# A change to a kernel

A Trainium2 kernel in raw Bass. Each change is traced through the code before it is run; then its result is given, and at the end why.

## The inputs

From the reference program:

~~~python
D_MODEL = 1024
BATCH = 1
SEQ = 256
DEPTH = 2
N_EVEN = (DEPTH + 1) // 2
N_ODD = DEPTH // 2
DEEPNORM_ALPHA = (2 * DEPTH) ** 0.25
DEEPNORM_BETA = (8 * DEPTH) ** -0.25
LN_EPS = 1e-5
RMS_EPS = 1e-6
SWA_HEADS = 8
SWA_KV_HEADS = 2
SWA_HEAD_DIM = 64
SWA_WINDOW = 128
SWA_BLOCK = 128
ROPE_DIM = SWA_HEAD_DIM // 4
ROPE_THETA = 500000.0
DN_HEADS = 4
DN_HEAD_DIM = 128
DN_CONV = 4
DN_CHUNK = 64
DN_QKV = 3 * DN_HEADS * DN_HEAD_DIM
EVEN_SPLITS = (SWA_HEADS * SWA_HEAD_DIM, SWA_KV_HEADS * SWA_HEAD_DIM, SWA_KV_HEADS * SWA_HEAD_DIM,
               DN_HEADS * DN_HEAD_DIM, DN_HEADS * DN_HEAD_DIM, DN_HEADS * DN_HEAD_DIM,
               DN_HEADS * DN_HEAD_DIM, DN_HEADS, DN_HEADS)
EVEN_PROJ = sum(EVEN_SPLITS)
MIX_WIDTH = SWA_HEADS * SWA_HEAD_DIM + DN_HEADS * DN_HEAD_DIM
SSM_D_INNER = 2 * D_MODEL
SSM_HEAD_DIM = 64
SSM_HEADS = SSM_D_INNER // SSM_HEAD_DIM
SSM_GROUPS = 4
SSM_STATE = 128
SSM_CONV = 4
SSM_CHUNK = 128
FFN_DIM = 2816
N_EXPERTS = 8
~~~

The reference program's inputs, by name, type and shape:

~~~text
x: float32 [1, 256, 1024]
ln_g: float32 [2, 2, 1024]
ln_b: float32 [2, 2, 1024]
even_w_in: float32 [1, 1024, 2824]
swa_sinks: float32 [1, 8]
dn_conv_w: float32 [1, 4, 1536]
dn_a_log: float32 [1, 4]
dn_dt_bias: float32 [1, 4]
dn_norm_w: float32 [1, 128]
even_w_out: float32 [1, 1024, 1024]
ssm_w_in: float32 [1, 1024, 5152]
ssm_conv_w: float32 [1, 4, 3072]
ssm_conv_b: float32 [1, 3072]
ssm_dt_bias: float32 [1, 32]
ssm_a_log: float32 [1, 32]
ssm_d: float32 [1, 32]
ssm_norm_w: float32 [1, 2048]
ssm_w_out: float32 [1, 2048, 1024]
ffn_w_gate: float32 [1, 1024, 2816]
ffn_w_up: float32 [1, 1024, 2816]
ffn_w_down: float32 [1, 2816, 1024]
moe_w_router: float32 [1, 1024, 8]
moe_b_router: float32 [1, 8]
moe_w_gate: float32 [1, 8, 1024, 3584]
moe_w_up: float32 [1, 8, 1024, 3584]
moe_w_down: float32 [1, 8, 3584, 1024]
~~~

## The kernel

This version passes the check below. Parts that the changes do not touch are left out, as marked.

~~~python
from contextlib import ExitStack
import numpy as np
import concourse.bass as bass
from concourse import mybir
ALU = mybir.AluOpType
ACT = mybir.ActivationFunctionType
F32 = mybir.dt.float32
BF16 = mybir.dt.bfloat16
F32R = mybir.dt.float32r
I32 = mybir.dt.int32
U32 = mybir.dt.uint32
AX = mybir.AxisListType.X
P = 128
SEQ = 256
TT = SEQ // P
D = 1024
KD = D // P
DEPTH = 2
ALPHA = (2 * DEPTH) ** 0.25
# ... lines 20 to 32 left out
SI = 2048
SH, SD, SG, SN = 32, 64, 4, 128
NX = SI // P
NXBC = NX + 2 * SG
# ... lines 37 to 49 left out
CUT = 3
RAW_D = 6
PPU = 2
PPE = 3 * ESTEPS * PPU
CUT_E = 4
assert PPE % RAW == 0 and 2 * PPE % CUT_E == 0
START = 2 * PPU
HEAD_STEPS = 4
STEADY = []
for _j in range(1, ESTEPS):
    STEADY += [(_j, 0), (_j, 1), (_j - 1, 2)]
LINKED = STEADY + [(ESTEPS, 0), (ESTEPS, 1), (ESTEPS - 1, 2)]
LONE = STEADY + [(ESTEPS - 1, 2)]
HEAD_END = START + 3 * PPU * HEAD_STEPS
N_GATE, N_KV, N_Q = 0, 8, 10
N_DN = (2, 3, 4, 5, 6, 7)
N0 = N_Q + 2
assert N0 % RAW_D == 0 and N0 % CUT == 0
N1 = N0 + 3 * FSTEPS
PROJ = []
for _g in range(NX // 4):
    PROJ += [(0, 3 * _g), (0, 3 * _g + 1), (1, 2 * _g), (0, 3 * _g + 2), (1, 2 * _g + 1)]
assert len(PROJ) == (NXBC + NX) // 2 and sum(1 - k for k, _ in PROJ) == NXBC // 2
# ... lines 73 to 79 stand in the diff
    return START + PPU * (LINKED if linked else LONE).index((step, what))
def stretch_end(linked):
    return START + PPU * len(LINKED if linked else LONE)
SCATTER_AT = [START + 5, START + 9, START + 15, START + 21]
PLACE_G = START + 29
PLACE_GATHER = START + 33
C_ID, C_TRI, C_TRIS = 0, P, 2 * P
C_LVL = 3 * P
C_AM = C_LVL + LEVELS * P
C_COS = C_AM + 2 * P
C_SIN = C_COS + TT * HALF
C_IOTA = C_SIN + TT * HALF
C_I8 = C_IOTA + P
C_W = C_I8 + E
def shape_constants():
    c = np.zeros((P, C_W), np.float32)
    r = np.arange(P)
    c[:, C_ID:C_ID + P] = np.eye(P)
    c[:, C_TRI:C_TRI + P] = r[:, None] <= r[None, :]
    c[:, C_TRIS:C_TRIS + P] = r[:, None] < r[None, :]
    for lv in range(LEVELS):
        b = 1 << lv
        same = (r[:, None] // (2 * b)) == (r[None, :] // (2 * b))
# ... lines 103 to 116 left out
def build(nc, dram, out, limit=99):
    with ExitStack() as ctx:
# ... lines 119 to 121 left out
        def sem(name):
            if name not in sems:
                sems[name] = ctx.enter_context(nc.semaphore(name))
            return sems[name]
        ps = ctx.enter_context(nc.psum_tensor("ps", [P, 8, 512], F32))
# ... lines 127 to 130 left out
        ones = sb("ones", [P])
        x_tok = sb("x_tok", [TT, D])
# ... lines 133 to 138 left out
        w_dt = sb("w_dt", [KD, SH])
# ... lines 140 to 144 left out
        ssm_al = sb("ssm_al", [SH])
        ssm_dtb = sb("ssm_dtb", [SH])
        ssm_db = sb("ssm_db", [SH])
        dcol = sb("dcol", [NX])
# ... lines 149 to 156 left out
            arena = early.enter_context(nc.sbuf_tensor("arena", [P, 27200], F32))
# ... lines 158 to 168 left out
        with ExitStack() as late:
            y_hi = late.enter_context(nc.sbuf_tensor("y_hi", [P, NX, SEQ], F32R))
# ... lines 171 to 191 left out
        tri = const[:, C_TRI:C_TRI + P]
# ... lines 193 to 195 left out
        def ssm_tap(k, j):
            return pcol[:, k * NXBC + j:k * NXBC + j + 1]
# ... lines 198 to 201 left out
        def ssm_cb(j):
            return pcol[:, P + CONV * NDN + NX + j:P + CONV * NDN + NX + j + 1]
# ... lines 204 to 279 left out
        xdec = take(SI)
        Btok = take(SG * SN)
        state = take(SI)
# ... lines 283 to 285 left out
        xbcT = take(NXBC, SEQ, at=CUT_END)
        zT = take(NX, SEQ)
        er = take(2, 512)
        yo = take(2, 512)
        ysq = [raw[:, RAW - 1, 0:1024], raw[:, RAW - 1, 1024:2048]] + [
            xbcT[:, NX + SG * i:NX + SG * i + SG, :].rearrange("p k t -> p (k t)") for i in range(2)]
# ... lines 292 to 295 left out
        sz = take(TT, SH)
        sdt = take(TT, SH)
        saz = take(TT, SH)
        se2 = take(TT, SH)
        dA = take(TT, SH)
        sea = take(SH)
        nacs = take(TT, SH)
        sdd = take(SH)
        sdec = take(SH)
        ymean = take(TT * SG)
        yrn = take(TT * SG)
        def y_bank(g):
            return 4 - 4 * (g % 2)
        def out_c(n):
            return (n - N2) % CUT
        def bc(ap, n):
            return ap.unsqueeze(2).to_broadcast([P, ap.shape[1], n])
        def over_heads(ap, n):
            return ap.unsqueeze(1).to_broadcast([P, n, ap.shape[1]])
# ... lines 315 to 335 left out
        def raw_before(i):
            return 16 * len(range(i, NPRE, RAW_D)) if i < RAW_D else 0
        block = ctx.enter_context(nc.Block())
        @block.sync
        def _(sp):
            sp.dma_start(x_tok[:, 0, :], dram["x"][0, 0:P, :]).then_inc(sem("x_loaded"), 16)
# ... lines 342 to 356 left out
            sp.sem_inc(d_lo_made, RAW_D)
            for n in range(N0):
                piece(n, n % RAW_D, pieces0[n])
                if n == RAW_D - 1:
# ... lines 361 to 363 left out
            sp.wait_ge(d_lo_made, RAW_D + N0)
# ... lines 365 to 379 left out
            piece(N1 - 1, (N1 - 1) % RAW_D, d_piece(FSTEPS - 1))
            if limit < 3:
                return
            for m, (kind, pair) in enumerate(PROJ):
                n = N1 + m
                piece(n, n % RAW_D, cols(w_in1, (SI if kind == 0 else 0) + 2 * P * pair, 2 * P))
            for i in range(N_OUT):
                n = N2 + i
                piece(n, n % RAW_D, rows(w_out1, 2 * i, 2))
# ... lines 389 to 391 left out
            for i in range(RAW):
                if i < RAW_D:
                    sp.wait_ge(d_lo_made, RAW_D + (NPRE - 1 - (NPRE - 1 - i) % RAW_D) + 1)
# ... lines 395 to 440 left out
        def _(pool):
            pool.memset(ones[:, :], 1.0).then_inc(sem("pool_set"), 1)
# ... lines 443 to 454 left out
            small(prow_b[CONV * NDN:CONV * NDN + NX, :], dram["ssm_norm_w"][0].rearrange("(j p) -> j p", p=P))
            small(prow_b[CONV * NDN + NX:CONV * NDN + NX + NXBC, :], dram["ssm_conv_b"][0].rearrange("(j p) -> j p", p=P))
            small(prow_a[0:CONV * NXBC, :], dram["ssm_conv_w"][0].rearrange("k (j p) -> (k j) p", p=P))
# ... lines 458 to 464 left out
            pool.wait_ge(d_lo_made, RAW_D + CUT)
            small(w_dt[:, :, :], cols(w_in1, SI + NXBC * P, SH), "params_loaded")
            small(ssm_al[:, :], row("ssm_a_log", 0), "params_loaded")
            small(ssm_dtb[:, :], row("ssm_dt_bias", 0), "params_loaded")
            small(ssm_db[:, :], row("ssm_d", 0), "params_loaded")
            small(w_rt[:, :, :], cols(dram["moe_w_router"][0], 0, E), "params_loaded")
            small(brt[:, :], row("moe_b_router", 0), "params_loaded")
            def join(n):
                pool.wait_ge(sem("xT_lo_made"), 4 * (n + 1))
                pool.tensor_tensor(xT[:, :, :], xT_hi[:, :, :].bitcast(F32), xT_lo[:, :, :].bitcast(F32), ALU.add
                                   ).then_inc(sem("xT_joined"), 1)
            join(0)
            for n in range(2 * DEPTH):
# ... lines 478 to 482 left out
                if n == 1 and limit > 3:
                    join(2)
                    pool.wait_ge(sem("y_mean"), 1)
                    pool.tensor_tensor(yrn[:, :], ymean[:, :], nhalf[:, 0:1].to_broadcast([P, TT * SG]), ALU.pow).then_inc(sem("y_rn"), 1)
        @block.scalar
        def _(act):
            act.dma_start(const[:, 0:P], dram["shape_consts"][:, 0:P]).then_inc(sem("x_loaded"), 16)
            act.dma_start(x_tok[:, 1, :], dram["x"][0, P:2 * P, :]).then_inc(sem("x_loaded"), 16)
# ... lines 491 to 494 left out
            def turn_high(n):
                for b in range(4):
                    t, q = b // 2, b % 2
                    act.wait_ge(sem("x_turned"), 4 * n + b + 1)
                    act.copy(xT_hi[:, 4 * q:4 * q + 4, t * P:(t + 1) * P], ps[:, b, :].rearrange("p (k t) -> p k t", k=4)
                             ).then_inc(sem("xT_hi_made"), 1)
            def dense_high(n, i, c, rounds):
                act.wait_ge(raw_loaded[i], 16 * rounds)
                act.wait_ge(d_piece_used, n + 1)
                size = piece_size(n)
                act.copy(w_hi[:, c, 0:size], raw[:, i, 0:size]).then_inc(sem("dense_hi_made"), 1)
            def turn_copies(n, quarters):
                for b in quarters:
                    t, q = b // 2, b % 2
                    act.wait_ge(sem("x_turned"), 4 * n + b + 1)
                    act.copy(xT[:, 4 * q:4 * q + 4, t * P:(t + 1) * P], ps[:, b, :].rearrange("p (k t) -> p k t", k=4)
                             ).then_inc(sem("xT_copied"), 1)
            act_step = [0]
            def link(ins):
                act_step[0] += 1
                ins.then_inc(sem("act_step"), 1)
                act.wait_ge(sem("act_step"), act_step[0])
            turn_high(0)
            for n in range(CUT):
                dense_high(n, n, n, 1)
# ... lines 520 to 522 left out
            for m in range(N_KV):
                n = m + CUT
                dense_high(n, n % RAW_D, n % CUT, n // RAW_D + 1)
# ... lines 526 to 533 left out
            act.activation(eadn[:, :], dn_al[:, :], ACT.Exp).then_inc(sem("dn_eb"), 1)
            act.wait_ge(sem("dn_z"), 1)
            act.activation(adn[:, :, :], adn[:, :, :], ACT.Exp, scale=-1.0).then_inc(sem("dn_e1"), 1)
            act.activation(ebdn[:, :, :], ba[:, :, 0:DH], ACT.Exp, scale=-1.0).then_inc(sem("dn_eb"), 1)
            act.wait_ge(sem("dn_e1"), 1)
            act.activation(e2dn[:, :, :], adn[:, :, :], ACT.Ln, bias=1.0).then_inc(sem("dn_e2"), 1)
            for b in range(4):
                act.wait_ge(sem("dn_ss"), b + 1)
                act.activation(rn[:, 512 * b:512 * b + 512], ps[:, b, :], ACT.Ln, bias=eps_rms[:, 0:1]).then_inc(sem("norm_ln"), 1)
            n = N0 - 1
            dense_high(n, n % RAW_D, n % CUT, n // RAW_D + 1)
            for b in range(4):
                act.wait_ge(sem("norm_ln"), b + 1)
                act.activation(rn[:, 512 * b:512 * b + 512], rn[:, 512 * b:512 * b + 512], ACT.Exp, scale=-0.5).then_inc(sem("dn_rn"), 1)
            act.wait_ge(sem("dn_cols"), 1)
            act.activation(dke[:, :], ddk[:, :], ACT.Exp).then_inc(sem("dn_dke"), 1)
            act.activation(egc1[:, :], ngc[:, 1, :], ACT.Exp, scale=-1.0).then_inc(sem("dn_dke"), 1)
            for t in range(TT):
                act.wait_ge(sem("dn_gcrow"), t + 1)
                for h in range(DH):
                    act.activation(decT[:, t * DH + h, :], ps[:, t, h * P:(h + 1) * P], ACT.Exp, bias=ngc[:, t, h:h + 1]
                                   ).then_inc(sem("dn_dec"), 1)
            def exponentials(n):
                act.wait_ge(sem("att_max"), 1)
                if n == 0:
                    act.activation(sdx[:, :, :], sdx[:, :, :], ACT.Exp).then_inc(sem("att_exp"), 1)
                for h in range(AH):
                    seg_ = s[:, h, 0:256] if n == 1 else s[:, h, 256:384]
                    act.activation(seg_, seg_, ACT.Exp, bias=nmx[:, n, h:h + 1], accum_out=den[:, n, h:h + 1]
                                   ).then_inc(sem("att_exp"), 1)
            def copy_p(b):
                act.wait_ge(sem("p_turned"), b + 1)
                act.copy(pT[:, 4 * b:4 * b + 4, :], ps[:, 7, :].rearrange("p (k t) -> p k t", k=4)).then_inc(sem("pT_copied_act"), 1)
            def copy_mix(b):
                act.wait_ge(sem("att_out"), b + 1)
                act.copy(mixT[:, 2 * b:2 * b + 2, :], ps[:, 6 + b, :].rearrange("p (k t) -> p k t", k=2)).then_inc(sem("mix_att"), 1)
            def attention(lv, half):
# ... lines 571 to 573 left out
                elif at == (5, 0):
                    exponentials(1)
                elif at == (6, 0):
                    copy_p(1)
                elif at == (6, 1):
                    copy_p(3)
            for lv in range(1, LEVELS):
                for t in range(TT):
                    act.wait_ge(sem("inv_P"), 2 * lv + t + 1)
                    act.copy(Pm[:, t * DH:(t + 1) * DH, :], ps[:, t, :].rearrange("p (h c) -> p h c", h=DH)).then_inc(sem("inv_P_copied"), 1)
# ... lines 584 to 586 left out
            act.copy(wT[:, :, :], ps[:, 2, :].rearrange("p (h c) -> p h c", h=DH)).then_inc(sem("dn_w_copied"), 1)
            copy_p(5)
            act.wait_ge(sem("dn_S"), 1)
            act.copy(S1[:, :, :], ps[:, 4, :].rearrange("p (h c) -> p h c", h=DH)).then_inc(sem("dn_S_copied"), 1)
# ... lines 591 to 593 left out
            link(act.activation(orn[:, :], oss[:, :], ACT.Ln, bias=eps_rms[:, 0:1], scale=1.0 / DD))
            act.activation(orn[:, :], orn[:, :], ACT.Exp, scale=-0.5).then_inc(sem("dn_orn"), 1)
            act.wait_ge(sem("o_turned"), 2)
            act.copy(mixT[:, 4:8, P:2 * P], ps[:, 1, :].rearrange("p (h c) -> p h c", h=DH)).then_inc(sem("mix_dn"), 1)
# ... lines 598 to 602 left out
            for n in range(N0, N0 + CUT):
                dense_high(n, n % RAW_D, n % CUT, n // RAW_D + 1)
            load_ln(1)
            turn_high(1)
            def ffn_silu(b, step):
                act.wait_ge(d_piece_used, 3 * step + (CUT + N0 + 2))
                act.activation(sg[:, b, :], ps[:, 2 * b, :], ACT.Silu).then_inc(sem("ffn_silu"), 1)
            with act.Fori(0, FSTEPS // 2) as i:
                dense_high(6 * i + (N0 + 3), 3, 0, i + (N0 // RAW_D + 1))
                ffn_silu(0, 2 * i)
                dense_high(6 * i + (N0 + 4), 4, 1, i + (N0 // RAW_D + 1))
                dense_high(6 * i + (N0 + 5), 5, 2, i + (N0 // RAW_D + 1))
                dense_high(6 * i + (N0 + 6), 0, 0, i + (N0 // RAW_D + 2))
                ffn_silu(1, 2 * i + 1)
                dense_high(6 * i + (N0 + 7), 1, 1, i + (N0 // RAW_D + 2))
                dense_high(6 * i + (N0 + 8), 2, 2, i + (N0 // RAW_D + 2))
            ffn_silu(0, FSTEPS - 1)
            if limit < 3:
                load_ln(2)
                act.wait_ge(sem("ln_loaded"), 112)
                return
            for n in range(N1, N1 + CUT):
                dense_high(n, n % RAW_D, n % CUT, n // RAW_D + 1)
# ... lines 626 to 634 stand in the diff
                        act.activation(xbcT[:, j, :], xbcT[:, j, :], ACT.Silu, bias=ssm_cb(j)).then_inc(sem("ssm_silu"), 1)
                else:
# ... lines 637 to 661 stand in the diff
                    act.wait_ge(sem("MT_made"), i - 1)
                for r in range(8):
# ... lines 664 to 669 stand in the diff
                    act.wait_ge(sem("yoff_added"), q - 1)
                act.activation(er[:, q % 2, :], ps[:, 1 + 2 * (q % 2), :], ACT.Exp).then_inc(sem("er_made"), 1)
            def y_high(g):
                act.wait_ge(sem("y_gated"), g + 1)
                for j in range(4 * g, 4 * g + 4):
                    last = act.activation(y_hi[:, j, :], xbcT[:, j, :], ACT.Copy, scale=ssm_nw(j))
                last.then_inc(sem("y_hi_made"), 1)
            def out_high(n):
                dense_high(n, n % RAW_D, out_c(n), n // RAW_D + 1)
            offset_decay(0)
            offset_decay(1)
            y_high(0)
            offset_decay(2)
            y_high(1)
            out_high(N2 + 1)
            offset_decay(3)
            y_high(2)
            y_high(3)
            for g in range(SG):
                act.activation(ysq[g], xbcT[:, 4 * g:4 * g + 4, :].rearrange("p k t -> p (k t)"), ACT.Square).then_inc(sem("ysq_made"), 1)
                if g == 0:
                    out_high(N2 + 2)
            for n in range(N2 + CUT, NPRE):
                out_high(n)
            def cut_high(n, it, odd):
# ... lines 695 to 697 left out
                act.copy(e_hi((n + 2 * odd) % CUT_E), raw[:, i, :]).then_inc(sem("hi_made"), 1)
# ... lines 699 to 711 left out
            act.activation(g1[:, :, :], dm[:, :, :], ACT.Exp).then_inc(sem("rt_e"), 1)
            def gathered_high(it):
                for q in range(2):
                    act.wait_ge(sem("xg_made"), count(2, it, (q + 1 + FIRST)))
                    act.copy(xg_hi[:, 4 * q:4 * q + 4, :], ps[:, 2 + q, :].rearrange("p (k t) -> p k t", k=4)
# ... lines 717 to 721 left out
            def turned(it, j):
                act.wait_ge(sem("eh_turned"), count(ESTEPS, it, (j + 1)))
                act.copy(ehT_hi[:, j % 2], ps[:, 4, :].rearrange("p (k t) -> p k t", k=4)).then_inc(sem("ehT_hi_made"), 1)
            def copy_G(it):
                act.wait_ge(sem("G_turned"), count(1, it, (1 + FIRST)))
                act.copy(G[:, :, :], ps[:, 7, 0:TT * P].rearrange("p (t c) -> p t c", t=TT)).then_inc(sem("G_copied"), 1)
            def output_high(it, n):
                act.wait_ge(piece_used, count(PPE, it, (CUT_E + n + 1)))
                act.wait_ge(sem("e_scattered"), count(4, it, FIRST))
                for h in range(2):
                    act.copy(oe_hi[:, h, :], ps[:, 5 + h, :]).then_inc(sem("oe_hi_made"), 1)
# ... lines 733 to 793 left out
        def _(dve):
            step = [0]
            def link(ins):
                step[0] += 1
                ins.then_inc(sem("dve_step"), 1)
                dve.wait_ge(sem("dve_step"), step[0])
            TTO, TS, STT = dve.tensor_tensor, dve.tensor_scalar, dve.scalar_tensor_tensor
            def four(ap):
                return ap.rearrange("p (k t) -> p k t", k=4)
            def turn_copies(n):
                dve.wait_ge(sem("x_turned"), 4 * n + 4)
# ... lines 805 to 816 left out
            def layer_norm(n, ready, x=x_tok, add=True):
                dve.wait_ge(sem("ln_loaded"), 32 * (n + 1) + 16)
                for t in range(TT):
                    xt = x[:, t, :]
                    dve.wait_ge(*ready[t])
                    if n == 2:
                        link(group_add(SG - 1, t))
                    elif add:
                        halves = xt.rearrange("p (b n) -> p b n", b=2)
                        link(STT(halves, halves, ALPHA, ps[:, 4 + 2 * t:6 + 2 * t, :], ALU.mult, ALU.add))
# ... lines 827 to 829 left out
                    TS(mv[:, t, 1:2], mv[:, t, 1:2], LN_EPS, None, ALU.add).then_inc(sem("ln_var"), 1)
                    link(STT(xt, xt, mv[:, t, 0:1], ln_gb[:, 0, :], ALU.subtract, ALU.mult))
                    dve.wait_ge(sem("ln_rstd"), TT * n + t + 1)
                    STT(xt, xt, rstd[:, t:t + 1], ln_gb[:, 1, :], ALU.mult, ALU.add).then_inc(sem("ln_done"), 1)
            def conv(chunks, src, dst, tap):
                for j in chunks:
                    last = TS(dst(j), src(j), tap(CONV - 1, j), None, ALU.mult)
                link(last)
                for k in range(1, CONV):
                    for j in chunks:
                        last = STT(dst(j)[:, k:SEQ], src(j)[:, 0:SEQ - k], tap(CONV - 1 - k, j), dst(j)[:, k:SEQ], ALU.mult, ALU.add)
# ... lines 841 to 849 left out
            dve.tensor_copy(pcol[:, 0:CONV * NXBC], ps[:, 7, 0:CONV * NXBC])
# ... lines 851 to 856 left out
            for m in range(N_KV):
                n = m + CUT
                dense_low(n, n % RAW_D, n % CUT)
                if m in N_DN:
# ... lines 861 to 866 left out
                    if q == 2:
                        dve.wait_ge(sem("ba_made"), 1)
                        link(dve.tensor_copy(ba[:, :, :], ps[:, 7, 256:256 + TT * 2 * DH].rearrange("p (t h) -> p t h", t=TT)))
                        link(TTO(zdn[:, :, :], ba[:, :, DH:2 * DH], over_heads(dn_dtb[:, :], TT), ALU.add))
                        STT(adn[:, :, :], zdn[:, :, :], -1.0, zdn[:, :, :], ALU.mult, ALU.max).then_inc(sem("dn_z"), 1)
            dve.wait_ge(sem("dn_e2"), 1)
            dve.wait_ge(sem("dn_eb"), 2)
            link(STT(gdn[:, :, :], zdn[:, :, :], 0.0, e2dn[:, :, :], ALU.max, ALU.add))
            link(STT(gdn[:, :, :], gdn[:, :, :], -1.0, over_heads(eadn[:, :], TT), ALU.mult, ALU.mult))
            link(TS(beta[:, :, :], ebdn[:, :, :], 1.0, None, ALU.add))
            dve.reciprocal(beta[:, :, :], beta[:, :, :]).then_inc(sem("dn_gb"), 1)
            n = N0 - 1
            dense_low(n, n % RAW_D, n % CUT)
            rn3 = rn[:, :].rearrange("p (k t) -> p k t", t=SEQ)
            dve.wait_ge(sem("dn_rn"), 2)
            STT(dnT[:, 0:4, :], dnT[:, 0:4, :], DD ** -0.5, rn3[:, 0:4, :], ALU.mult, ALU.mult).then_inc(sem("dn_qk"), 1)
# ... lines 883 to 888 left out
            link(TS(ngc[:, :, :], ps[:, 3, 0:TT * DH].rearrange("p (t h) -> p t h", t=TT), -1.0, None, ALU.mult))
            TTO(ddk[:, :], ps[:, 3, 8:12], ngc[:, 0, :], ALU.add).then_inc(sem("dn_cols"), 1)
# ... lines 891 to 907 left out
            TTO(x2, r4[2], r4[3], ALU.add).then_inc(sem("rope_done"), 1)
# ... lines 909 to 927 left out
            def level(lv):
# ... lines 929 to 931 left out
                for t in range(TT):
                    hs = slice(t * DH, (t + 1) * DH)
                    TTO(LT[:, lv % 2, hs, :], AT[:, hs, :], over_heads(mask, DH), ALU.mult).then_inc(sem("inv_L"), 1)
# ... lines 935 to 941 left out
            def mask_scores(b):
                dve.wait_ge(sem("scores"), b + 1)
                bank = ps[:, 7 - b % 2, :]
                if b < 4:
                    ins = STT(s[:, 2 * b:2 * b + 2, 0:256], bank.rearrange("p (h k) -> p h k", h=2), AD ** -0.5,
                              over_heads(am, 2), ALU.mult, ALU.add)
                else:
                    ins = STT(s[:, 4 * (b - 4):4 * (b - 4) + 4, 256:384], four(bank), AD ** -0.5,
                              over_heads(am[:, P:2 * P], 4), ALU.mult, ALU.add)
                ins.then_inc(sem("scores_masked"), 1)
            def maximum(n):
# ... lines 953 to 955 left out
                else:
                    link(dve.tensor_reduce(mx[:, 0, :], s[:, :, 256:384], AX, ALU.max))
                    link(TTO(mx[:, :, :], mx[:, :, :], over_heads(sinks[:, :], 2), ALU.max))
                    link(TS(nmx[:, :, :], mx[:, :, :], -1.0, None, ALU.mult))
                    TTO(sdx[:, :, :], nmx[:, :, :], over_heads(sinks[:, :], 2), ALU.add).then_inc(sem("att_max"), 1)
            def divide(n):
                dve.wait_ge(sem("att_exp"), 1 + AH * (n + 1))
                link(TTO(den[:, n, :], den[:, n, :], sdx[:, n, :], ALU.add))
# ... lines 964 to 969 left out
            def attention(lv, half):
# ... lines 971 to 974 left out
                elif at == (1, 0):
                    copy_qk(2)
                elif at == (1, 1):
                    mask_scores(0)
                    mask_scores(1)
                elif at == (2, 0):
                    mask_scores(2)
                    mask_scores(3)
                elif at == (2, 1):
# ... lines 984 to 986 left out
                elif at == (3, 1):
                    maximum(0)
                elif at == (5, 1):
                    divide(0)
                elif at == (6, 0):
# ... lines 992 to 995 left out
            for lv in range(LEVELS):
                attention(lv, 0)
                for t in range(TT):
                    hs = slice(t * DH, (t + 1) * DH)
                    if lv == 0:
                        dve.wait_ge(sem("inv_L"), t + 1)
                        TTO(XT[:, hs, :], over_heads(ident, DH), LT[:, 0, hs, :], ALU.subtract)
                        dve.wait_ge(sem("inv_P"), t + 1)
                        TTO(X[:, hs, :], over_heads(ident, DH), four(ps[:, t, :]), ALU.subtract).then_inc(sem("inv_X"), 1)
# ... lines 1005 to 1028 left out
            link(TTO(o[:, 4:8, :], o[:, 4:8, :], four(ps[:, 1, :]), ALU.add))
            link(TTO(osq[:, :, :], o[:, :, :], o[:, :, :], ALU.mult))
            dve.tensor_reduce(oss[:, :], osq[:, :, :], AX, ALU.add).then_inc(sem("dn_oss"), 1)
            dve.wait_ge(sem("dn_orn"), 1)
            link(TTO(o[:, :, :], o[:, :, :], bc(orn[:, :], P), ALU.mult))
            link(TTO(o[:, :, :], o[:, :, :], over_heads(dn_nw[:, :], TT * DH), ALU.mult))
# ... lines 1035 to 1041 left out
            for n in range(N0, N0 + 2):
                dense_low(n, n % RAW_D, n % CUT)
# ... lines 1044 to 1057 left out
                dense_low(6 * i + (N0 + 3), 3, 0)
                ffn_h(0, 2 * i)
                dense_low(6 * i + (N0 + 4), 4, 1)
                dense_low(6 * i + (N0 + 5), 5, 2)
                dense_low(6 * i + (N0 + 6), 0, 0)
                ffn_h(1, 2 * i + 1)
                dense_low(6 * i + (N0 + 7), 1, 1)
                dense_low(6 * i + (N0 + 8), 2, 2)
            ffn_h(0, FSTEPS - 1)
            if limit >= 3:
                for n in range(N1, N1 + 2):
                    dense_low(n, n % RAW_D, n % CUT)
            layer_norm(1, [(sem("ffn_tile"), 1), (d_piece_used, CUT + N1)])
            if limit < 3:
                return
            turn_low(2)
            n = N1 + 2
            dense_low(n, n % RAW_D, n % CUT)
            for m, (kind, q) in enumerate(PROJ):
                if m == DT_AT + 1:
                    dve.wait_ge(sem("params_loaded"), 16 * 6)
                    dve.tensor_copy(dcol[0:64, :], ssm_db[0:64, :].rearrange("p (j r) -> p j r", r=2)[:, :, 0])
                    link(dve.tensor_copy(dcol[64:128, :], ssm_db[64:128, :].rearrange("p (j r) -> p j r", r=2)[:, :, 1]))
# ... lines 1081 to 1086 stand in the diff
                if kind == 0:
# ... lines 1088 to 1105 stand in the diff
            def y_diag(i):
                t, g = i // SG, i % SG
                dve.wait_ge(sem("y_made"), i + 1)
                for c in range(4):
                    j = 4 * g + c
                    yj = xbcT[:, j, t * P:(t + 1) * P]
                    last = STT(yj, yj, dcol[:, j:j + 1], ps[:, 4 + i % 2, c * P:(c + 1) * P], ALU.mult, ALU.add)
                last.then_inc(sem("y_added"), 1)
                if t == 0:
                    dve.wait_ge(sem("y_added"), i + 1)
                    dve.wait_ge(sem("z_silu"), NX // 2)
                    gated(g, 0)
            def gated(g, t):
                yg = xbcT[:, 4 * g:4 * g + 4, t * P:(t + 1) * P]
                link(TTO(yg, yg, zT[:, 4 * g:4 * g + 4, t * P:(t + 1) * P], ALU.mult))
            for i in range(TT * SG):
                if i == 2:
                    dve.wait_ge(sem("state_made"), SG)
                    dense_low(N2, N2 % RAW_D, out_c(N2))
                dve.wait_ge(sem("seg_made"), 8 * (i + 1))
                dve.wait_ge(sem("cb_copied"), TT)
                if i >= 2:
                    dve.wait_ge(sem("y_made"), i - 1)
                TTO(MT[:, i % 2], seg[:, i % 2], over_heads(cb[:, i, :], 8), ALU.mult).then_inc(sem("MT_made"), 1)
                if i:
                    y_diag(i - 1)
            y_diag(TT * SG - 1)
            dve.wait_ge(sem("y_added"), TT * SG)
            def offset_add(q):
# ... lines 1135 to 1137 left out
                TTO(yq, yq, four(yo[:, q % 2, :]), ALU.add).then_inc(sem("yoff_added"), 1)
# ... lines 1139 to 1141 left out
            def y_low(g):
                dve.wait_ge(sem("y_hi_made"), g + 1)
                for j in range(4 * g, 4 * g + 4):
                    last = STT(y_lo(j), xbcT[:, j, :], ssm_nw(j), y_hi[:, j, :].bitcast(F32), ALU.mult, ALU.subtract)
                last.then_inc(sem("y_ready"), 1)
            def out_low(n):
                dense_low(n, n % RAW_D, out_c(n))
            def group_add(g, t):
                xt = x_tok[:, t, :].rearrange("p (b n) -> p b n", b=2)
                b = y_bank(g) + 2 * t
                return STT(xt, ps[:, b:b + 2, :], yrn[:, SG * t + g:SG * t + g + 1], xt, ALU.mult, ALU.add)
# ... lines 1153 to 1158 left out
            out_low(N2 + 1)
            y_low(2)
            y_low(3)
            out_low(N2 + 2)
            dve.wait_ge(sem("y_ss"), 1)
            TS(ymean[:, :], ps[:, 0, 0:TT * SG], 1.0 / (SI // SG), RMS_EPS, ALU.mult, ALU.add).then_inc(sem("y_mean"), 1)
            for n in range(N2 + CUT, NPRE):
                out_low(n)
                g = (n - N2 - CUT - 1) // 2
                if n - N2 - CUT - 1 == 2 * g and g >= 0:
# ... lines 1169 to 1172 left out
                    dve.wait_ge(d_piece_used, CUT + N2 + 2 * g + 2)
# ... lines 1174 to 1176 left out
            dve.wait_ge(d_piece_used, CUT + N2 + 6)
# ... lines 1178 to 1192 left out
            def select_rows(e, it, places):
                dve.wait_ge(sem("xg_made"), count(2, it, FIRST))
                dve.wait_ge(sem("G_turned"), count(1, it, FIRST))
                for t in range(TT):
                    ins = TS(sel_rows[:, t, :], iota, places[:, t, bass.ds(e, 1)], None, ALU.is_equal)
# ... lines 1198 to 1200 left out
            link(TTO(lg[:, :, :], ps[:, 4, 0:TT * E].rearrange("p (t e) -> p t e", t=TT), over_heads(brt[:, :], TT), ALU.add))
# ... lines 1202 to 1206 left out
            for t in range(TT):
                TS(oh1[:, t, :], iota8, idxf[:, t, 0:1], None, ALU.is_equal)
                link(TS(oh2[:, t, :], iota8, idxf[:, t, 1:2], None, ALU.is_equal))
            TTO(sel[:, :, :], oh1[:, :, :], oh2[:, :, :], ALU.add).then_inc(sem("sel_made"), 1)
            dve.wait_ge(sem("ranks"), 1)
            ps_rank = ps[:, 4, 32:32 + TT * E].rearrange("p (t e) -> p t e", t=TT)
            link(STT(rank[:, :, :], ps_rank, 1.0, sel[:, :, :], ALU.add, ALU.mult))
            link(TS(rank[:, :, :], rank[:, :, :], -1.0, None, ALU.add))
            select_rows(0, (0, 0), rank)
            dve.wait_ge(sem("rt_e"), 1)
            link(TS(g2[:, :, :], g1[:, :, :], 1.0, None, ALU.add))
            link(dve.reciprocal(g2[:, :, :], g2[:, :, :]))
            link(TTO(g1[:, :, :], g1[:, :, :], g2[:, :, :], ALU.mult))
            for t in range(TT):
                link(TS(comb[:, t, :], oh1[:, t, :], g2[:, t, :], None, ALU.mult))
                link(STT(comb[:, t, :], oh2[:, t, :], g1[:, t, :], comb[:, t, :], ALU.mult, ALU.add))
            cut_low(2, (0, 0), 0)
            link(TS(rank2[:, :, :], rank[:, :, :], -float(P), None, ALU.add))
            link(dve.tensor_reduce(cnt[:, :], ps[:, 4, 64:64 + E], AX, ALU.max))
            link(TS(cnt[:, :], cnt[:, :], -float(P), 0.0, ALU.add, ALU.max))
            dve.tensor_copy(over[:, :].bitcast(I32), cnt[:, :]).then_inc(sem("overflow_known"), 1)
            for t in range(TT):
                last = TS(yacc[:, t, :], x_tok[:, t, :], ALPHA, None, ALU.mult)
# ... lines 1230 to 1245 left out
            def add(e, it, q, bank):
# ... lines 1247 to 1249 left out
                STT(yq, ps[:, bank, :], comb[:, q // 2, bass.ds(e, 1)], yq, ALU.mult, ALU.add).then_inc(sem("e_added"), 1)
# ... lines 1251 to 1255 left out
            def expert_head(it, odd, previous, previous_e):
                for n in range(START, HEAD_END):
                    if previous is not None:
                        if n in (START, START + 2):
                            output_low(previous, (n - START) // 2)
                        if n - 1 in SCATTER_AT:
                            add(previous_e, previous, SCATTER_AT.index(n - 1), 7)
# ... lines 1263 to 1268 left out
            def expert_rest(it, odd, following, e, following_e, places):
# ... lines 1270 to 1282 left out
                if not linked:
# ... lines 1284 to 1286 left out
                    for q in range(2 * TT):
                        add(e, it, q, 7 if q % 2 == 0 else 4)
# ... lines 1289 to 1319 left out
            layer_norm(3, [(sem("e_added"), 4 * E + FIRST)] * TT, x=yacc, add=False)
        @block.tensor
        def _(pe):
            mm = pe.matmul
            def turn_tile(n, t):
                if n:
                    pe.wait_ge(sem("ln_done"), TT * (n - 1) + t + 1)
                for q in range(2):
                    for k in range(4):
                        c = 4 * q + k
                        last = pe.transpose(ps[:, 2 * t + q, k * P:(k + 1) * P], x_tok[:, t, c * P:(c + 1) * P], ident)
                    last.then_inc(sem("x_turned"), 1)
# ... lines 1332 to 1353 left out
            def columns(n, c, bank):
                pe.wait_ge(d_lo_made, n + (RAW_D + 1))
# ... lines 1356 to 1359 left out
            def halves(n, width, place):
                for half in range(2):
                    c = (n + half) % CUT
                    pe.wait_ge(d_lo_made, RAW_D + n + half + 1)
# ... lines 1364 to 1376 left out
            pe.transpose(ps[:, 7, 0:CONV * NXBC], prow_a[0:CONV * NXBC, :], ident[0:CONV * NXBC, 0:CONV * NXBC])
# ... lines 1378 to 1393 left out
            for b in range(4):
                pe.wait_ge(sem("dn_sq"), b + 1)
                mm(ps[:, b, :], ones[:, :], sq[:, 512 * b:512 * b + 512], start=True, stop=True).then_inc(sem("dn_ss"), 1)
# ... lines 1397 to 1400 left out
            mm(ps[:, 3, 0:8], tri, g8, start=True, stop=True)
            mm(ps[:, 3, 8:12], ones[:, :], gdn[:, 0, :], start=True, stop=True).then_inc(sem("dn_gc"), 1)
# ... lines 1403 to 1411 left out
            for t in range(TT):
                mm(ps[:, t, :], identb[:, :], over_heads(maskb[:, :], 4), start=True, stop=False)
                for h in range(DH):
                    last = mm(ps[:, t, h * P:(h + 1) * P], gdn[:, t, h:h + 1].to_broadcast([P, P]), tri, start=False, stop=h == DH - 1)
# ... lines 1416 to 1456 left out
            def turn_p(b):
# ... lines 1458 to 1460 left out
                elif b % 2 == 0:
# ... lines 1462 to 1479 left out
            def attention(lv, half):
# ... lines 1481 to 1484 left out
                elif at == (1, 0):
                    turn_qk(2)
                elif at == (1, 1):
                    score_products(0)
                    score_products(1)
                elif at == (2, 0):
                    score_products(2)
                    score_products(3)
                elif at == (2, 1):
                    score_products(4)
                    score_products(5)
                elif at == (6, 0):
                    turn_p(0)
                    turn_p(1)
                elif at == (6, 1):
# ... lines 1500 to 1572 left out
            def ffn_down(n, c, step, close):
                pe.wait_ge(d_lo_made, n + (RAW_D + 1))
# ... lines 1575 to 1589 left out
            pe.wait_ge(sem("xT_lo_made"), 8)
            columns(N0, 0, 0)
            columns(N0 + 1, 1, 1)
            with pe.Fori(0, FSTEPS // 2) as i:
                columns(6 * i + (N0 + 2), 2, 2)
                columns(6 * i + (N0 + 3), 0, 3)
                ffn_down(6 * i + (N0 + 4), 1, 2 * i, False)
                columns(6 * i + (N0 + 5), 2, 0)
                columns(6 * i + (N0 + 6), 0, 1)
                ffn_down(6 * i + (N0 + 7), 1, 2 * i + 1, False)
            ffn_down(N1 - 1, (N1 - 1) % CUT, FSTEPS - 1, True)
            turn(2)
            if limit < 3:
                return
            pe.wait_ge(sem("xT_lo_made"), 12)
            for m, (kind, q) in enumerate(PROJ):
                n = N1 + m
                if kind == 0 and q >= 4:
                    pe.wait_ge(sem("ssm_conv"), q - 3)
                if m == DT_AT:
                    pe.wait_ge(sem("xT_joined"), 2)
                    pe.wait_ge(sem("params_loaded"), 16 * 6)
# ... lines 1612 to 1649 stand in the diff
                    pe.wait_ge(sem("ssm_cols"), 1)
                    pe.wait_ge(sem("B_copied"), 1)
                if i == 1:
                    pe.wait_ge(sem("cb_copied"), TT)
                if i >= 2:
                    pe.wait_ge(sem("seg_made"), 8 * (i - 1))
                for b in range(2):
                    bank = ps[:, 2 * (i % 2) + b, :]
                    mm(bank, identb[:, :], over_heads(maskb[:, :], 4), start=True, stop=False)
                    for r in range(4):
                        h = 8 * g + 4 * b + r
                        last = mm(bank[:, r * P:(r + 1) * P], dA[:, t, h:h + 1].to_broadcast([P, P]), tri, start=False, stop=r == 3)
                last.then_inc(sem("acs_rows"), 1)
            def y_products(i):
                t, g = i // SG, i % SG
                pe.wait_ge(sem("MT_made"), i + 1)
                if i == 0:
                    pe.wait_ge(sem("state_copied"), SG)
                if i >= 2:
                    pe.wait_ge(sem("y_added"), i - 1)
                for r in range(8):
                    h = 8 * g + r
# ... lines 1672 to 1686 stand in the diff
                    mm(ps[:, b, c * P:(c + 1) * P], state[:, j * P:(j + 1) * P], xbcT[:, NX + SG + q, P:2 * P], start=True, stop=True)
                    for r in range(2):
# ... lines 1689 to 1694 stand in the diff
                pe.wait_ge(d_lo_made, RAW_D + n + 1)
                whi, wlo = [w[:, out_c(n), :].rearrange("p (k n) -> p k n", k=2) for w in (w_hi, w_lo)]
                ts_ = slice(t * P, (t + 1) * P)
                for h in range(2):
                    cs = slice(512 * h, 512 * h + 512)
                    out_ap = ps[:, y_bank(g) + 2 * t + h, :]
                    for kk in range(2):
                        k = 2 * i + kk
                        mm(out_ap, y_hi[:, k, ts_], whi[:, kk, cs], start=k % 4 == 0, stop=False)
                        mm(out_ap, y_hi[:, k, ts_], wlo[:, kk, cs], start=False, stop=False)
                        last = mm(out_ap, y_lo(k)[:, ts_], whi[:, kk, cs], start=False, stop=k % 4 == 3)
                return last
            pe.wait_ge(sem("y_added"), TT * SG)
            for g in range(SG):
                if g == 1:
                    pe.wait_ge(sem("yoff_added"), 4)
                    pe.wait_ge(sem("ysq_made"), SG)
                    for t in range(TT):
                        for q in range(SG):
                            for c in range(4):
                                last = mm(ps[:, 0, SG * t + q:SG * t + q + 1], ysq[q][:, c * SEQ + t * P:c * SEQ + (t + 1) * P], ones[:, 0:1],
                                          start=c == 0, stop=c == 3)
                    last.then_inc(sem("y_ss"), 1)
# ... lines 1718 to 1720 left out
                if g < SG - 1:
# ... lines 1722 to 1741 left out
            mm(ps[:, 4, 40:40 + E], ones[:, :], sel[:, 0, :], start=False, stop=True)
            mm(ps[:, 4, 64:64 + E], ones[:, :], sel[:, 0, :], start=True, stop=False)
            mm(ps[:, 4, 64:64 + E], ones[:, :], sel[:, 1, :], start=False, stop=True).then_inc(sem("ranks"), 1)
            def gather(it):
                pe.wait_ge(sem("sel_rows_made"), count(1, it, 1))
                for q in range(2):
                    for k in range(4):
                        c = 4 * q + k
                        for t in range(TT):
                            last = mm(ps[:, 2 + q, k * P:(k + 1) * P], x_tok[:, t, c * P:(c + 1) * P], sel_rows[:, t, :],
# ... lines 1752 to 1796 left out
            def scatter(it, q, bank, behind):
# ... lines 1798 to 1800 left out
                elif q >= behind:
# ... lines 1802 to 1884 left out
~~~

## The check

Each version is built for the chip and then run in the instruction-level simulator with its race detector on. The run must end, and the outputs must be finite and agree with the reference within bounds. A version can fail by a data race, a semaphore race, a deadlock, NaN or inf, wrong values, a read of memory that it has not written, or a refusal by the build. The simulator fills memory that was never written with NaN and refuses most reads of bytes that still belong to an earlier tile.

## Change 1, to the kernel above

~~~diff
--- before.py
+++ after.py
@@ -73,7 +73,7 @@
 N2 = N1 + len(PROJ)
 N_OUT = NX // 2
 NPRE = N2 + N_OUT
-DT_AT = 3
+DT_AT, SP_AT, ACS_AT = 3, 5, 8
 def dn_bank(q):
     return q if q < 4 else q + 2
 def place(step, what, linked=True):
@@ -626,9 +626,18 @@
             load_ln(2)
             turn_high(2)
             for m, (kind, q) in enumerate(PROJ):
+                if m == SP_AT:
+                    act.wait_ge(sem("params_loaded"), 16 * 6)
+                    act.activation(sea[:, :], ssm_al[:, :], ACT.Exp).then_inc(sem("ssm_sp"), 1)
+                    act.wait_ge(sem("ssm_z"), 1)
+                    link(act.activation(saz[:, :, :], saz[:, :, :], ACT.Exp, scale=-1.0))
+                    act.activation(se2[:, :, :], saz[:, :, :], ACT.Ln, bias=1.0).then_inc(sem("ssm_sp"), 1)
                 n = N1 + m + CUT
                 if n < N2:
                     dense_high(n, n % RAW_D, n % CUT, n // RAW_D + 1)
+                if m == ACS_AT + 2:
+                    act.wait_ge(sem("x_turned"), 4 * 3)
+                    act.activation(x_tok[:, :, :], x_tok[:, :, :], ACT.Copy, scale=ALPHA)
                 if kind == 0:
                     act.wait_ge(sem("ssm_conv"), q + 1)
                     for j in (2 * q, 2 * q + 1):
@@ -637,25 +646,14 @@
                     act.wait_ge(d_piece_used, CUT + N1 + m + 1)
                     act.activation(zT[:, 2 * q:2 * q + 2, :], ps[:, 4 + q % 4, :].rearrange("p (k t) -> p k t", k=2), ACT.Silu
                                    ).then_inc(sem("z_silu"), 1)
-            act.wait_ge(sem("ssm_z"), 1)
-            link(act.activation(saz[:, :, :], saz[:, :, :], ACT.Exp, scale=-1.0))
-            act.activation(se2[:, :, :], saz[:, :, :], ACT.Ln, bias=1.0).then_inc(sem("ssm_sp"), 1)
-            act.wait_ge(sem("params_loaded"), 16 * 6)
-            act.activation(sea[:, :], ssm_al[:, :], ACT.Exp).then_inc(sem("ssm_sp"), 1)
+            act.wait_ge(sem("ssm_cols"), 1)
+            act.activation(sdec[:, :], sdd[:, :], ACT.Exp).then_inc(sem("ssm_dec"), 1)
             act.wait_ge(sem("B_turned"), 1)
             act.copy(Btok[:, :], ps[:, 0, :]).then_inc(sem("B_copied"), 1)
-            act.wait_ge(sem("ssm_cols"), 1)
-            act.activation(sdec[:, :], sdd[:, :], ACT.Exp).then_inc(sem("ssm_dec"), 1)
             for t in range(TT):
                 act.wait_ge(sem("cb_made"), t + 1)
                 act.copy(cb[:, 4 * t:4 * t + 4, :], ps[:, 2 + t, :].rearrange("p (g c) -> p g c", g=SG)).then_inc(sem("cb_copied"), 1)
-            for g in range(SG):
-                act.wait_ge(sem("state_made"), g + 1)
-                act.copy(state[:, 512 * g:512 * g + 512], ps[:, 4 + g, :]).then_inc(sem("state_copied"), 1)
-            dense_high(N2, N2 % RAW_D, out_c(N2), N2 // RAW_D + 1)
-            act.wait_ge(sem("x_turned"), 4 * 3)
-            act.activation(x_tok[:, :, :], x_tok[:, :, :], ACT.Copy, scale=ALPHA)
-            for i in range(TT * SG):
+            def segments(i):
                 t, g = i // SG, i % SG
                 act.wait_ge(sem("acs_rows"), i + 1)
                 if i >= 2:
@@ -664,6 +662,14 @@
                     h = 8 * g + r
                     act.activation(seg[:, i % 2, r, :], ps[:, 2 * (i % 2) + r // 4, (r % 4) * P:(r % 4 + 1) * P], ACT.Exp,
                                    bias=nacs[:, t, h:h + 1]).then_inc(sem("seg_made"), 1)
+            segments(0)
+            for g in range(SG):
+                act.wait_ge(sem("state_made"), g + 1)
+                act.copy(state[:, 512 * g:512 * g + 512], ps[:, 4 + g, :]).then_inc(sem("state_copied"), 1)
+            segments(1)
+            dense_high(N2, N2 % RAW_D, out_c(N2), N2 // RAW_D + 1)
+            for i in range(2, TT * SG):
+                segments(i)
             def offset_decay(q):
                 act.wait_ge(sem("yoff_made"), q + 1)
                 if q >= 2:
@@ -1081,6 +1087,14 @@
                     dve.wait_ge(sem("dt_proj"), 1)
                     link(TTO(sz[:, :, :], ps[:, 7, 0:TT * SH].rearrange("p (t h) -> p t h", t=TT), over_heads(ssm_dtb[:, :], TT), ALU.add))
                     STT(saz[:, :, :], sz[:, :, :], -1.0, sz[:, :, :], ALU.mult, ALU.max).then_inc(sem("ssm_z"), 1)
+                if m == ACS_AT - 1:
+                    dve.wait_ge(sem("ssm_sp"), 2)
+                    link(STT(sdt[:, :, :], sz[:, :, :], 0.0, se2[:, :, :], ALU.max, ALU.add))
+                    STT(dA[:, :, :], sdt[:, :, :], -1.0, over_heads(sea[:, :], TT), ALU.mult, ALU.mult).then_inc(sem("dA_made"), 1)
+                if m == ACS_AT:
+                    dve.wait_ge(sem("acs_made"), 1)
+                    link(TS(nacs[:, :, :], ps[:, 7, 64:64 + TT * SH].rearrange("p (t h) -> p t h", t=TT), -1.0, None, ALU.mult))
+                    TTO(sdd[:, :], ps[:, 7, 128:160], nacs[:, 0, :], ALU.add).then_inc(sem("ssm_cols"), 1)
                 n = N1 + m + CUT
                 if n < N2:
                     dense_low(n, n % RAW_D, n % CUT)
@@ -1088,18 +1102,12 @@
                     dve.wait_ge(d_piece_used, CUT + N1 + m + 1)
                     conv((2 * q, 2 * q + 1), lambda j: ps[:, (j // 2) % 4, (j % 2) * SEQ:(j % 2 + 1) * SEQ],
                          lambda j: xbcT[:, j, :], ssm_tap).then_inc(sem("ssm_conv"), 1)
-            dve.wait_ge(sem("ssm_sp"), 2)
-            link(STT(sdt[:, :, :], sz[:, :, :], 0.0, se2[:, :, :], ALU.max, ALU.add))
-            STT(dA[:, :, :], sdt[:, :, :], -1.0, over_heads(sea[:, :], TT), ALU.mult, ALU.mult).then_inc(sem("dA_made"), 1)
             for t in range(TT):
                 for q in range(4):
                     dve.wait_ge(sem("xs_turned"), 4 * t + q + 1)
                     TTO(xdt[:, t, 512 * q:512 * q + 512].rearrange("p (h d) -> p h d", d=SD),
                         ps[:, 4 * t + q, :].rearrange("p (h d) -> p h d", d=SD), bc(sdt[:, t, 8 * q:8 * q + 8], SD), ALU.mult
                         ).then_inc(sem("xdt_made"), 1)
-            dve.wait_ge(sem("acs_made"), 1)
-            link(TS(nacs[:, :, :], ps[:, 1, 0:TT * SH].rearrange("p (t h) -> p t h", t=TT), -1.0, None, ALU.mult))
-            TTO(sdd[:, :], ps[:, 1, 64:96], nacs[:, 0, :], ALU.add).then_inc(sem("ssm_cols"), 1)
             dve.wait_ge(sem("ssm_dec"), 1)
             TTO(xdec[:, :].rearrange("p (h d) -> p h d", d=SD), xdt[:, 0, :].rearrange("p (h d) -> p h d", d=SD),
                 bc(sdec[:, :], SD), ALU.mult).then_inc(sem("xdec_made"), 1)
@@ -1612,38 +1620,43 @@
                     for t in range(TT):
                         last = token_major(ps[:, 7, t * SH:(t + 1) * SH], w_dt, t)
                     last.then_inc(sem("dt_proj"), 1)
+                if m == ACS_AT:
+                    pe.wait_ge(sem("dA_made"), 1)
+                    mm(ps[:, 7, 64:128], tri, dA[:, :, :].rearrange("p t h -> p (t h)"), start=True, stop=True)
+                    mm(ps[:, 7, 128:160], ones[:, :], dA[:, 0, :], start=True, stop=True).then_inc(sem("acs_made"), 1)
                 if kind == 1 and q == 3:
-                    pe.wait_ge(sem("ssm_z"), 1)
+                    pe.wait_ge(sem("ssm_cols"), 1)
                 if kind == 1 and q >= 4:
                     pe.wait_ge(sem("z_silu"), q - 3)
                 columns(n, n % CUT, (0 if kind == 0 else 4) + q % 4)
-            pe.wait_ge(sem("ssm_silu"), NXBC)
             for t in range(TT):
                 for q in range(4):
-                    if t == 1 and q == 0:
+                    if t == 0:
+                        pe.wait_ge(sem("ssm_silu"), 4 * q + 4)
+                        pe.wait_ge(sem("ssm_conv"), NX // 2 + q + 1)
+                    elif q == 0:
                         pe.wait_ge(sem("z_silu"), NX // 2)
                     for c in range(4):
                         j = 4 * q + c
                         last = pe.transpose(ps[:, 4 * t + q, c * P:(c + 1) * P], xbcT[:, j, t * P:(t + 1) * P], ident)
                     last.then_inc(sem("xs_turned"), 1)
-            pe.wait_ge(sem("xdt_made"), 4)
-            pe.wait_ge(sem("dA_made"), 1)
-            mm(ps[:, 1, 0:64], tri, dA[:, :, :].rearrange("p t h -> p (t h)"), start=True, stop=True)
-            mm(ps[:, 1, 64:96], ones[:, :], dA[:, 0, :], start=True, stop=True).then_inc(sem("acs_made"), 1)
+            pe.wait_ge(sem("ssm_silu"), NXBC)
+            pe.wait_ge(sem("xdt_made"), 1)
             for g in range(SG):
                 last = pe.transpose(ps[:, 0, g * P:(g + 1) * P], xbcT[:, NX + g, 0:P], ident)
             last.then_inc(sem("B_turned"), 1)
+            pe.wait_ge(sem("xdt_made"), 4)
             for t in range(TT):
                 for g in range(SG):
                     last = mm(ps[:, 2 + t, g * P:(g + 1) * P], xbcT[:, NX + g, t * P:(t + 1) * P],
                               xbcT[:, NX + SG + g, t * P:(t + 1) * P], start=True, stop=True)
                 last.then_inc(sem("cb_made"), 1)
-            pe.wait_ge(sem("B_copied"), 1)
-            pe.wait_ge(sem("xdec_made"), 1)
-            pe.wait_ge(sem("xdt_made"), 8)
-            for g in range(SG):
-                mm(ps[:, 4 + g, :], Btok[:, g * P:(g + 1) * P], xdec[:, 512 * g:512 * g + 512], start=True, stop=True
-                   ).then_inc(sem("state_made"), 1)
+            def state_products():
+                pe.wait_ge(sem("xdec_made"), 1)
+                pe.wait_ge(sem("xdt_made"), 8)
+                for g in range(SG):
+                    mm(ps[:, 4 + g, :], Btok[:, g * P:(g + 1) * P], xdec[:, 512 * g:512 * g + 512], start=True, stop=True
+                       ).then_inc(sem("state_made"), 1)
             def acs_rows(i):
                 t, g = i // SG, i % SG
                 if i == 0:
@@ -1672,15 +1685,11 @@
                     last = mm(ps[64 * (r % 2):64 * (r % 2) + 64, 4 + i % 2, (r // 2) * P:(r // 2 + 1) * P],
                               xdt[:, t, SD * h:SD * (h + 1)], MT[:, i % 2, r, :], start=True, stop=True)
                 last.then_inc(sem("y_made"), 1)
-            acs_rows(0)
-            for i in range(TT * SG):
-                if i + 1 < TT * SG:
-                    acs_rows(i + 1)
-                y_products(i)
-            pe.wait_ge(sem("seg_made"), 8 * TT * SG)
-            for q in range(4):
+            def offset_products(q):
                 b = 2 * (q % 2)
-                if q >= 2:
+                if q < 2:
+                    pe.wait_ge(sem("seg_made"), 8 * (TT * SG - 1 + q))
+                else:
                     pe.wait_ge(sem("yoff_added"), q - 1)
                 for c in range(4):
                     j = 4 * q + c
@@ -1689,6 +1698,16 @@
                         last = mm(ps[64 * r:64 * r + 64, b + 1, c * P:(c + 1) * P], dA[:, 1, 2 * j + r:2 * j + r + 1].to_broadcast([P, SD]),
                                   tri, start=True, stop=True)
                 last.then_inc(sem("yoff_made"), 1)
+            acs_rows(0)
+            state_products()
+            for i in range(TT * SG):
+                if i + 1 < TT * SG:
+                    acs_rows(i + 1)
+                else:
+                    offset_products(0)
+                y_products(i)
+            for q in range(1, 4):
+                offset_products(q)
             def y_out(i, t):
                 n, g = N2 + i, i // 2
                 pe.wait_ge(sem("y_ready"), g + 1)
~~~

### Trace

1. The hunks in order.
 - Constants: `SP_AT=5` and `ACS_AT=8` are added.
 - ACT projection loop: `sea`, `saz` and `se2` (sem `ssm_sp`) move to m=5, and the `x_tok` scaling by ALPHA moves to m=10.
 - ACT tail: `sdec` now comes before `Btok`. `segments(0)` comes before the state copies, and `segments(1)` before `dense_high(N2)`.
 - DVE loop: `sdt` and `dA` at m=7; `nacs` and `sdd` at m=8, read from bank 7 instead of bank 1.
 - DVE tail: the old copies of both are removed.
 - PE loop: the cumulative products go to bank 7, columns 64:160, at m=8. The z q=3 wait changes from `ssm_z` to `ssm_cols`.
 - PE tail: finer waits for the transposes, B turned after `xdt_made` 1, `state_products` after `acs_rows(0)`, and `offset_products(0)` before `y_products(7)`.

2. PROJ by hand: m0 (0,0), m1 (0,1), m2 (1,0), m3 (0,2), m4 (1,1), m5 (0,3), m6 (0,4), m7 (1,2), m8 (0,5), m9 (1,3), m10 (0,6), through m18 (0,11) and m19 (1,7). Kind 0 uses bank q%4 and kind 1 uses bank 4+q%4. Bank 7 is therefore written by dt at m3, the new products at m8, z q=3 at m9 and z q=7 at m19.

3. Can the new waits form a cycle? PE posts `dt_proj` at m3. DVE reads it at m4 and posts `ssm_z`. ACT at m5 waits for that and brings `ssm_sp` to 2. DVE waits for 2 at the head of m7, where its own iterations through m6 need only PE pieces through m6 and ACT high parts through its m6. PE at m8 waits `dA_made`, having finished m7. The d_lo of piece N1+7 came in DVE's m4, so PE reaches that point. DVE m7 then does `dense_low(N1+10)`, whose high part waits `d_piece_used` N1+11, that is piece N1+7, which PE issued before m8. DVE m8 waits `acs_made`, posted by PE before its m8 columns. PE m9 waits `ssm_cols`, posted at the head of DVE m8 before any need for piece N1+8. No cycle forms.

4. Is bank 7 shared unsafely? At m8 PE writes `ps[:, 7, 64:128]` and `128:160`. DVE's read of the dt columns 0:64 precedes `ssm_z` and so precedes `dA_made`. The next writer, z q=3, waits `ssm_cols`, which rides on the `sdd` operation after a linked `nacs` operation. ACT's first read of bank 7 belongs to z q=3. The Trainium skill (PSUM page) says `first_mm` clears bits, not data, so two closed groups at disjoint columns keep both results. The widths fit: TT*SH = 64 for 64:128, and SH = 32 for 128:160. Both groups are single start/stop products.

5. Are operands ready and right? `ssm_sp` now counts `sea` first and `se2` second. The only printed wait is for 2, so both are complete, and ACT makes both increments. The `params_loaded` wait for 96 covers six DMAs (`w_dt`, `ssm_al`, `ssm_dtb`, `ssm_db`, `w_rt`, `brt`), the full total. `sdt` is linked before `dA` and before its later use in `xdt`. `nacs` is linked before `sdd`, and ACT waits `ssm_cols` before `sdec` and before using `nacs` as bias. `se2`, `sea`, `dA`, `sdt`, `nacs` and `sdd` are taken beside `sz` and `saz`, which were already written at m4, and are successive takes. No printed take overlaps them with `xbcT` or `zT`.

6. Does the early `x_tok` scaling race? At m10 ACT waits `x_turned` 12, the last of the third turn, and that turn itself waited on the layer norm of both tiles. The projections read `xT_hi` and `xT_lo` (the dt one at m3 reads `xT`), not `x_tok`. The next printed reader, `group_add`, comes after `y_high` work that ACT runs later in its queue. Once-only scaling is retained since the old line is removed.

7. Do the finer transposes overrun banks? For t=0, q=0 PE waits `ssm_silu` 4 and `ssm_conv` 9: chunks 0..3 are final and conv q=8 has released bank 0. For q=1: 8 and 10, bank 1. For q=3: 16 and 12, bank 3. Silu increments once per chunk, so the counts match. At t=1 `z_silu` 8 frees banks 4..7, and all sixteen x chunks are already final.

8. B goes to bank 0 after `xdt_made` 1, which is DVE's read of bank 0. `ssm_silu` 24 precedes it, so chunks 16..23 exist. The cb products in banks 2 and 3 wait `xdt_made` 4. Bank 1 is not used between `xdt` and `acs_rows(0)`, which follows the wait for 4.

9. The wait on `B_copied` has left the state products. Is `Btok` read too early? `acs_rows(0)` runs first and holds `pe.wait_ge(sem("B_copied"), 1)`, so the same PE queue has met it. That wait also frees bank 0 for the rows. `state_products` writes banks 4..7 after `xdt_made` 8 and `xdec_made`.

10. Tail order. `segments(0)` needs only `acs_rows` 1, issued ahead of the state products. PE's `acs_rows(1)` waits `cb_copied` 2, made before `segments(0)`. `y_products(0)` waits `MT_made` 1 and `state_copied` 4, and neither needs `segments(1)`. ACT then gets `acs_rows` 2 and does `segments(1)` and `dense_high(N2)`. DVE's i=0 and i=1 need seg counts 8 and 16. At i=2 it waits `dense_high(N2)`, already ahead of `segments(2)` on ACT. `segments(2)` needs `MT_made` 1, and `acs_rows(2)` needs seg 8. The chain proceeds.

11. `out_c(N2)` is 0, while N2%CUT is 2 (N1 divides by 3, and 20 leaves 2). Slot 0 was last read by piece N2-2, yet the wait inside `dense_high` covers only through N2-3. ACT has met `state_made` 4 by then, and PE posts it after all the columns. DVE also waits `state_made` before its low half. The gap closes.

12. `offset_products(0)` writes banks 0 and 1 at i=7 after seg 56, so `segments(6)` has read them. `acs_rows(7)` holds banks 2 and 3, and q=1 waits 64. `y_products(7)` uses bank 5. ACT's `offset_decay(0)` still follows `segments(7)`. `offset_products(2)` waits `yoff_added` 1, which follows the DVE's final y_diag; `y_products(7)`, which that y_diag needs, was issued before q=1. The bodies of `offset_add` are partly left out, but their order relative to `y_added` is unchanged.

13. Placement of `seg` is left out. Its first write now may overlap the state products reading `Btok` and `xdec`; these are separate successive takes in the printed lines, and nothing shows an overlap. The riskiest new access is the bank 7 product at m8 and its reads; `dA_made`, `acs_made` and `ssm_cols` order it on both sides. No fault remains in the printed lines, so the forecast is that the version passes.

Verdict before the run: it passes the check (chance of passing: 87 in 100).

### Result

The version failed with a data race.

~~~text
RaceCondition: Single-core race (core 0)
READ(arena) without proper synchronization with prior op WRITE(arena) which is DVE instruction #405, but this READ is only synchronized with DVE instructions through #404.
Prior Instruction I-4378 : DVE TensorTensor wait:S[xs_turned]>=1 out=[dt.float32@arena_set:[[27200, 128], [1, 512]]] in=[dt.float32@ps_set:[[4096, 128], [1, 512]], dt.float32@arena_set+26688:[[27200, 128], [1, 8], [0, 64]]] op=AluOpType.mult  update:S[xdt_made]++1
Current Instruction I-4394 : DVE TensorTensor wait:S[ssm_dec]>=1 out=[dt.float32@arena_set+4096:[[27200, 128], [1, 2048]]] in=[dt.float32@arena_set:[[27200, 128], [1, 2048]], dt.float32@arena_set+27072:[[27200, 128], [1, 32], [0, 64]]] op=AluOpType.mult  update:S[xdec_made]++1
~~~

## Trying a fix

The message names two DVE instructions. The prior one, #405 (I-4378, wait `xs_turned` 1), writes `arena` columns 0:512: the first `xdt` product, t=0, q=0. The current one (I-4394, wait `ssm_dec` 1) writes `xdec` at 4096 and reads columns 0:2048, the four t=0 products. DVE is known complete only through #404.

Before the change DVE waited here for `acs_made`, which PE posted after `xdt_made` 4, so the wait covered those writes. The change moves `acs_made` to m=8, before any `xdt` product. `ssm_dec` follows only `ssm_cols`, from DVE's m=8, so it proves nothing about `xdt`.

A repair must make DVE wait for its own `xdt_made`. Four increments cover the bytes read; 8 counts every one posted by then. Waiting directly before `xdec` keeps the early cumulative products.

~~~diff
--- before.py
+++ after.py
@@ -1109,4 +1109,5 @@
                         ps[:, 4 * t + q, :].rearrange("p (h d) -> p h d", d=SD), bc(sdt[:, t, 8 * q:8 * q + 8], SD), ALU.mult
                         ).then_inc(sem("xdt_made"), 1)
+            dve.wait_ge(sem("xdt_made"), 2 * 4)
             dve.wait_ge(sem("ssm_dec"), 1)
             TTO(xdec[:, :].rearrange("p (h d) -> p h d", d=SD), xdt[:, 0, :].rearrange("p (h d) -> p h d", d=SD),
~~~

The wait makes all eight `xdt` writes complete before `xdec` reads four of them, and leaves no increment of `xdt_made` uncounted. It cannot deadlock: all eight products stand earlier in DVE's queue, and PE's eight transposes do not wait for `xdec`. The `sdt`, `nacs` and `sdd` chains are still linked or crossed by semaphores. The remaining risk is a second fault behind this one, in the reordered tail or in left-out lines such as `offset_add`. Chance of passing: 87 in 100.

The patched version passed the check.

The run confirms that a wait on `xdt_made` before `xdec` ends the race; the patched version was not run on a chip. The wait is real order, but more than needed: four increments cover the read, and 8 also holds `xdec` behind the t=1 products. No part of the change is taken back. A wait on `xdt_made` is not the only repair: a DVE wait for any DVE compute instruction behind the four t=0 products would cover the read too. `ssm_dec` follows more than `ssm_cols`, since ACT waits for `ssm_conv` 12 earlier in its queue, but none of those waits rests on an `xdt` product. "PE's eight transposes" are eight groups of four.

## Why change 1 failed

The rule comes from the message: a read must be synchronized with the earlier write even when both are on DVE's queue. Before the change a second guard stood beside the `acs_made` wait: `link(TS(nacs...))` waited for a DVE instruction issued behind all eight products. It left with that wait. The wait on `ssm_dec` stayed but lost its cover: it rests on `ssm_cols`, and the `sdd` operation that posts `ssm_cols` had stood behind all eight products.

On a chip, the Trainium skill (VectorE page) measured stale same-engine reads with no semaphore, and says one intervening DVE op removed them. Four t=1 products intervene here, so those measurements point to an objection of the checker only; this kernel was not run on a chip.

The trace in hindsight. No step visited the `xdec` product. Step 1 noted "DVE tail: the old copies of both are removed" without listing the wait and the link that left with them. Step 5 followed `sdec` as far as ACT and stopped before its DVE reader. Step 9 checked that PE waits for `xdt_made` 8 and `xdec_made`, so it covered readers of the results and assumed that `xdec` itself had been formed from finished `xdt`.

The kernel's own `link` helper, which makes DVE wait on its own step, showed that DVE order alone is not relied upon. Step 13's "No fault remains in the printed lines" was therefore false. The counts in steps 2, 3, 7 and 11 stand on recount, and the patched version showed no second fault.

To carry over. When a block with a `link`, a cross-engine wait or an increment that a later wait rests on is moved off one place in an engine's queue, check each later reader on that queue against the writes issued before the block, and find the wait that still covers them.
